# A change to a kernel

A Trainium2 kernel in Tile. Each change is traced through the code before it is run; then its result is given, and at the end why.

## The inputs

From the reference program:

~~~python
D_MODEL = 1024
BATCH = 1
SEQ = 2048
DEPTH = 1
D_MIX = D_MODEL
HEAD_DIM = 64
N_Q_HEADS = 8
N_KV_HEADS = 2
Q_PER_KV = N_Q_HEADS // N_KV_HEADS
D_ATTN = N_Q_HEADS * HEAD_DIM
D_CONV = D_MIX - D_ATTN
CONV_WIDTH = 31
WINDOW = 128
BLOCK = 128
N_BUCKETS = 32
MAX_EXACT = N_BUCKETS // 2
MAX_DISTANCE = 128
D_FF = int(math.ceil(8 * D_MODEL / 3 / 256) * 256)
EPS = 1e-6
D_Q = N_Q_HEADS * HEAD_DIM
D_KV = N_KV_HEADS * HEAD_DIM
D_IN = D_Q + 2 * D_KV + 2 * D_CONV
kernel_name = "hymba_conformer_swa_sink_hybrid"
_drawn_inputs = setup_inputs
def setup_inputs(seed: int = 0) -> dict:
    key = jax.random.key(seed)
    ks = jax.random.split(key, 20)
    f = jnp.float32
    nrm = lambda k, shp, sc: jax.random.normal(k, shp, f) * sc
    gain = lambda k, n: 1.0 + 0.05 * jax.random.normal(k, (n,), f)
    return {
        "x": jax.random.normal(ks[0], (BATCH, SEQ, D_MODEL), f),
        "mix_pre_g": gain(ks[1], D_MODEL),
        "mix_post_g": gain(ks[2], D_MODEL),
        "ffn_pre_g": gain(ks[3], D_MODEL),
        "ffn_post_g": gain(ks[4], D_MODEL),
        "w_in": nrm(ks[5], (D_MODEL, D_IN), D_MODEL ** -0.5),
        "conv_dw": nrm(ks[6], (CONV_WIDTH, D_CONV), CONV_WIDTH ** -0.5),
        "conv_dw_b": nrm(ks[7], (D_CONV,), 0.02),
        "conv_ln_g": gain(ks[8], D_CONV),
        "conv_ln_b": nrm(ks[9], (D_CONV,), 0.02),
        "w_conv_pw": nrm(ks[10], (D_CONV, D_CONV), D_CONV ** -0.5),
        "attn_sinks": nrm(ks[11], (N_Q_HEADS,), 0.5),
        "rel_bias": nrm(ks[12], (N_BUCKETS, N_Q_HEADS), 0.5),
        "w_out": nrm(ks[13], (D_MIX, D_MODEL), D_MIX ** -0.5),
        "w_gate": nrm(ks[14], (D_MODEL, D_FF), D_MODEL ** -0.5),
        "w_up": nrm(ks[15], (D_MODEL, D_FF), D_MODEL ** -0.5),
        "w_down": nrm(ks[16], (D_FF, D_MODEL), D_FF ** -0.5),
    }
def setup_inputs(seed=0):
    import zlib
    import numpy as np
    out = dict(_drawn_inputs(seed))
    spreads = {}
    factors = {'conv_ln_b': 3.676, 'attn_sinks': 8.0}
    for name, (base, spread) in spreads.items():
        noise = np.random.default_rng([zlib.crc32(name.encode()), seed]).standard_normal(out[name].shape)
        drawn = base * np.exp(spread * noise) if base else spread * noise
        out[name] = __import__('jax').numpy.asarray(drawn.astype(out[name].dtype))
    for name, factor in factors.items():
        out[name] = (out[name] * factor).astype(out[name].dtype)
    return out
~~~

## The kernel

This version passes the check below. Parts that the changes do not touch are left out, as marked.

~~~python
import math
from contextlib import ExitStack
import numpy as np
import concourse.bacc as bacc
import concourse.bass as bass
import concourse.tile as tile
from concourse import bass_utils, mybir
from concourse._compat import with_exitstack
from concourse.masks import make_identity
F32 = mybir.dt.float32
F32R = mybir.dt.float32r
BF16 = mybir.dt.bfloat16
I8 = mybir.dt.int8
I32 = mybir.dt.int32
AF = mybir.ActivationFunctionType
ALU = mybir.AluOpType
PSUM = bass.MemoryType.PSUM
DRAM = bass.MemoryType.DRAM
S = 2048
D = 1024
DFF = 2816
P = 128
T = 512
NT = S // T
KC = D // P
NF = DFF // P
TAPS = 31
HALO = TAPS - 1
EPS = 1e-6
NEG = -1e30
@with_exitstack
def layer_kernel(ctx, tc, x, xT, cols, rows, sinks, relb, onehot, w_in, w_four, w_pw, w_out, w_gate, w_up, w_down, out):
    nc = tc.nc
    ctx.enter_context(nc.allow_non_contiguous_dma(reason="broadcast and skewed constant loads"))
    cst = ctx.enter_context(tc.tile_pool(name="cst", bufs=1))
    sb = ctx.enter_context(tc.tile_pool(name="sb", bufs=1))
    ps = ctx.enter_context(tc.tile_pool(name="ps", bufs=1, space=PSUM))
    dr = ctx.enter_context(tc.tile_pool(name="dr", bufs=1, space=DRAM))
    uid = [0]
    lab = ["X0"]
    def nm(s):
        uid[0] += 1
        return f"{s}@{lab[0]}_{uid[0]}"
    BUFS = dict(x=4, p=4, wx=1, gb=2, hl=8, ql=4, chl=5, mid=4, mb=2, fa=4, at=2, fc=3, glu=2, g2=1, y2=1, yt=1, raw=2, w=6, vd=2)
    def t_(tag, shape, dt=F32):
        return sb.tile(list(shape), dt, tag=tag, name=nm(tag), bufs=BUFS[tag])
    def f4(tag, shape=(P, D)):
        return t_(tag, shape)
    def f2(tag, shape=(P, T)):
        return t_(tag, shape)
    def hl(tag):
        return t_(tag, (P, 2, T), F32R)
    def sm(n, dt=F32):
        kind = "A" if lab[0][0] == "G" else lab[0][0]
        return sb.tile([P, 8], dt, tag="sm" + kind, name=nm("sm"), bufs={"C": 8, "W": 4}.get(kind, 16))[:, 0:n]
    def bank(tag, bufs):
        return ps.tile([P, T], F32, tag=tag, name=nm(tag), bufs=bufs)
    mm = lambda: bank("mm", 4)
    tr = lambda: bank("tr", 3)
    ct = lambda: bank("ct", 1)
# ... lines 61 to 63 left out
    def dve(op):
        def emit(*args, **kw):
# ... lines 66 to 68 left out
            elif pace["main"] is not None and pace["main"] is not pace["tied"]:
                tc.add_manual_dep(
# ... lines 71 to 84 left out
    def mat(*args, **kw):
        r = nc.tensor.matmul(*args, **kw)
        if not inlane[0]:
            lead_pe[0] = r
        return r
    def tied(r):
        if lead_pe[0] is not None and lead_pe[0] is not r:
            after_first(lead_pe[0], r)
        return r
    later = []
    def defer(n, emit):
        later.append([n, emit])
    def run_later():
        for item in later:
            item[0] -= 1
        while later and later[0][0] <= 0:
            later.pop(0)[1]()
    def split_w(raw, tag, low=None, made=False, on_pool=True):
        w = tag if not isinstance(tag, str) else hl(tag)
        if made:
            nc.sync.dma_start(w[:, 1].bitcast(F32), low)
        act(w[:, 0], raw, AF.Copy)
        if not made:
            (ptt if on_pool else vtt)(w[:, 1], raw, w[:, 0].bitcast(F32), ALU.subtract)
            if low is not None:
                (nc.gpsimd if on_pool or lab[0][0] == "W" else nc.sync).dma_start(low, w[:, 1].bitcast(F32))
        return w
    def weight(src, low, made, raw=None, on_pool=True):
        if raw is None:
            raw = t_("raw", (P, 2, T))
            nc.sync.dma_start(raw, src)
        return [split_w(raw[:, n], "w", low[n], made, on_pool) for n in range(2)]
    def kweight(u, made, raw=None):
        hs = weight(w_in[u].rearrange("p (a b) -> p a b", a=2), lo_in[u], made, raw, False)
        return [(hs[k // 4][:, 0, (k % 4) * P : (k % 4 + 1) * P], hs[k // 4][:, 1, (k % 4) * P : (k % 4 + 1) * P]) for k in range(KC)]
    def rsqrt(ssq, n, mean_over, beside_taps=True):
        v = sm(n)
        y = sm(n)
        t = sm(n)
        vts(v, ssq, 1.0 / mean_over, EPS, ALU.mult, ALU.add)
        vts(y.bitcast(I32), v.bitcast(I32), 1, None, ALU.logical_shift_right)
        vts(y.bitcast(I32), y.bitcast(I32), -1, 0x5F3759DF, ALU.mult, ALU.add)
        for _ in range(3):
            if beside_taps:
                ptt(t, y, y, ALU.mult)
                ptt(t, t, v, ALU.mult)
                nc.gpsimd.tensor_scalar(t, t, -0.5, 1.5, ALU.mult, ALU.add)
                ptt(y, t, y, ALU.mult)
            else:
                vtt(t, y, y, ALU.mult)
                stt(t, v, -0.5, t, ALU.mult, ALU.mult)
                stt(y, t, 1.5, y, ALU.add, ALU.mult)
        return y
    def rsqrt_one(a, b, behind):
        v, y, w, vs = (sm(1) for _ in range(4))
        first = stt(v, a, EPS, b, ALU.add, ALU.add)
        if behind is not None:
            after_first(behind, first)
        vts(y.bitcast(I32), v.bitcast(I32), 1, None, ALU.logical_shift_right)
        vts(y.bitcast(I32), y.bitcast(I32), -1, 0x5F3759DF, ALU.mult, ALU.add)
        vts(vs, v, -(2.0**-13), None, ALU.mult)
        for f, d in ((v, -3.0), (v, -12.0), (vs, 3 * 2.0**-5)):
            stt(w, y, f, y, ALU.mult, ALU.mult)
            stt(y, w, d, y, ALU.add, ALU.mult)
        return y
    def after_first(first, r, how=mybir.DependencyClass.NoSync):
        tc.add_manual_dep(
            r.ins,
            first.ins.name,
            mybir.DependencyInfo(how, mybir.DependencyReason.DATA),
            reason="order",
        )
    def three(o, pairs, first=True, last=True):
        n = 3 * len(pairs)
        i = 0
        for (sh, sl), (mh, ml) in pairs:
            for a, b in ((sh, mh), (sh, ml), (sl, mh)):
                mat(o, a, b, start=first and i == 0, stop=last and i == n - 1)
                i += 1
    lo_in = dr.tile([2 * KC - 2, 2, P, T], F32, name="lo_in")
    lo_out = dr.tile([2, KC, P, T], F32, name="lo_out")
    ident = cst.tile([P, P], F32, name="ident")
    make_identity(nc, ident)
    NCOL = cols.shape[1]
    colt = cst.tile([P, NCOL], F32, name="colt")
    nc.sync.dma_start(colt, cols)
    junk = cst.tile([P, D], BF16, name="junk")
# ... lines 172 to 182 left out
    ones = cst.tile([P, 1], F32, name="ones")
# ... lines 184 to 192 left out
    lnh = cst.tile([P, 8], F32, name="lnh")
    vts(lnh, colt[:, 20:28], 0.5, None, ALU.mult)
    snk = cst.tile([P, 8], F32, name="snk")
    nc.sync.dma_start(snk, sinks.partition_broadcast(P))
    nsnk = cst.tile([P, 8], F32, name="nsnk")
    vts(nsnk, snk, -1.0, None, ALU.mult)
    mixT = dr.tile([KC, P, S], F32, name="mixT")
    h_scr = dr.tile([S, D], F32, name="h_scr")
    w_join = dr.tile([4, P, D], F32, name="w_join")
    neg = cst.tile([P, 1], F32, name="neg")
    nc.vector.memset(neg, NEG)
    upper = cst.tile([P, P], I8, name="upper")
# ... lines 205 to 208 left out
    kz = cst.tile([P, 2, P + T], F32R, name="kz")
    nc.gpsimd.memset(kz[:, :, 0:P].bitcast(F32), 0.0)
    vtok = cst.tile([P, 5, P], F32, name="vtok")
    glu_scr = dr.tile([4, P, S], F32, name="glu_scr")
    hn_scr = dr.tile([S, D], F32, name="hn_scr")
    y_scr = dr.tile([4, P, S], F32, name="y_scr")
# ... lines 215 to 217 left out
    def load_x(t):
        lab[0] = f"A{t}"
        xs = []
        for i in range(4):
            xt = f4("x", (P, 2, T))
            nc.sync.dma_start(xt, xT[2 * i : 2 * i + 2, :, t * T : (t + 1) * T].rearrange("c p t -> p c t"))
            xs.append(xt)
        started.add(f"x{t}")
        return [xs]
    rn = {}
    def row_norms(ts, tag):
        lab[0] = f"A{ts[0]}"
        n = 4 * len(ts)
        ssq = sm(n)
        for i in range(n):
            xt = f4(tag)
            r0 = ts[0] * T + i * P
            nc.sync.dma_start(xt, x[r0 : r0 + P])
            act(junk, xt, AF.Square, accum_out=ssq[:, i : i + 1])
        r = rsqrt(ssq, n, D)
        for j, t in enumerate(ts):
            rn[t] = r[:, 4 * j : 4 * j + 4]
    def sum_squares(t, xs):
        lab[0] = f"A{t}"
        acc = f2("gb")
        for i in range(4):
            sq = f4("wx", (P, 2, T))
            act(sq, xs[i], AF.Square)
            for j in range(2):
                if i == 0 and j == 0:
                    continue
                vtt(acc, sq[:, 0] if i == 0 else acc, sq[:, j], ALU.add)
        return acc
    def norm_x(t, xs, acc):
        lab[0] = f"A{t}"
        bank_of = mm if t else ct
# ... lines 254 to 287 left out
    def stage_a(t, hn, done_with, hooks, post=None):
        L = f"A{t}"
        lab[0] = L
        rb = None
        def proj(u, bank_of=mm):
            raw = None
            if post and u in (6, 7):
                if u == 6:
                    early_raw.append(t_("yt", (P, 2, 2, T)))
                raw = early_raw[0][:, u - 6]
                nc.sync.dma_start(raw, w_in[u].rearrange("p (a b) -> p a b", a=2))
            w = kweight(u, t > 0, raw)
            o = bank_of()
            for k in range(KC):
                three(o, [(w[k], (hn[k][:, 0], hn[k][:, 1]))], k == 0, k == KC - 1)
            return o
# ... lines 304 to 325 left out
        def step(u):
            if u in hooks:
                hooks[u]()
            lab[0] = L
# ... lines 330 to 411 left out
    def stage_b(t):
        L = f"B{t}"
        q = qs[t]
        def freed(r):
            done_.append(r)
# ... lines 417 to 474 left out
        def back(b):
# ... lines 476 to 482 left out
            for g in range(2):
# ... lines 484 to 488 left out
                for i in range(4):
                    nc.tensor.transpose(o[:, i * P : (i + 1) * P], pr[:, 4 * g + i], ident)
                freed(act(pg[:, 1], o, AF.Copy))
                if not first:
# ... lines 493 to 500 left out
                    )
                pt.append(pg)
                yield 0.9
            yield YP
            lab[0] = L
            o = tr()
            lead = None
            for kb in (1,) if first else (0, 1):
                for g in (1, 0):
                    sl = slice(64 * g, 64 * g + 64)
                    r = mat(o[sl], vtok[:, b + 1, sl] if kb else vd[:, sl], pt[g][:, kb], start=first or kb == 0, stop=kb == 1)
                    if lead is None:
                        lead = r
                        pq = tc.cur_priority
# ... lines 515 to 525 left out
        live = {}
        def scores():
            for b in range(4):
                yield from front(b)
                if 0 < b < 3:
                    yield from back(b - 1)
        def rest():
            yield from back(2)
            yield YC
            yield from back(3)
        return scores(), rest()
    def conv_in(t, c):
        n = T if t < 2 else 2 * T
        g = (t_("glu", (P, 544)) if t < 2 else t_("g2", (P, HALO + 2 * T)))[:, 0 : HALO + n]
        if t == 0:
            nc.vector.memset(g[:, 0:HALO], 0.0)
            nc.sync.dma_start(g[:, HALO:], glu_scr[c, :, 0:T])
        else:
            nc.sync.dma_start(g, glu_scr[c, :, t * T - HALO : t * T + n])
        y = f2("fc") if t < 2 and c % 2 else t_("y2", (P, 2 * T))[:, 0:n]
        vts(y, g[:, 0:n], dwh[:, c, 0:1], dwb[:, c : c + 1], ALU.mult, ALU.add)
        return g, y
    def turner(yts, ycs, bank_of):
        def turn(c):
            b = bank_of()
            for s in range(4):
                nc.tensor.transpose(b[:, s * P : (s + 1) * P], ycs[c][:, s * P : (s + 1) * P], ident)
            n = 4 // len(yts)
            for i, yt in enumerate(yts):
                act(yt[:, :, c * P : (c + 1) * P], b[:, i * n * P : (i + 1) * n * P].rearrange("p (s c) -> p s c", c=P), AF.Copy)
        return turn
    def stage_taps(t):
        L = f"C{t}"
        n = T if t < 2 else 2 * T
        for c in range(4):
            while f"g{t if t < 2 else 3}{c}" not in started:
                yield None
            lab[0] = L
            g, y = conv_in(t, c)
            for j in range(1, TAPS):
                stt(y, g[:, j : j + n], dwh[:, c, j : j + 1], y, ALU.mult, ALU.add)
                yield 0.68 if t < 2 else 1.28
                lab[0] = L
            nc.sync.dma_start(y_scr[c, :, t * T : t * T + n], y)
            yield 0.68
    def stage_tail(t, bank_of=ct, sink=None, held=lambda c: False):
        L = f"C{t}"
        lab[0] = L
        if sink:
            yts = [t_("mid", (P, 2, 4 * P)) for _ in range(2)]
        else:
            yts = [t_("yt", (P, 4, 4 * P))]
        ycs = []
        turn = turner(yts, ycs, bank_of)
        ahead, step_, rest_, back_ = PACE[t > 1]
        def load(c):
            lab[0] = L
            if c < 4:
                ycs.append(f2("at" if sink else "fc"))
                nc.sync.dma_start(ycs[c], y_scr[c, :, t * T : (t + 1) * T])
        if ahead:
            load(0)
            yield ahead
        for c in range(4):
            load(c + 1 if ahead else c)
            turn(c)
            yield step_
        lab[0] = L
        rows_ = [yt[:, s] for yt in yts for s in range(yt.shape[1])]
        mv = sm(8).rearrange("p (s a) -> p s a", a=2)
        for s in range(4):
            st = sm(6)
            nc.vector.bn_stats(st, rows_[s])
            nc.vector.bn_aggr(mv[:, s], st)
        r = rsqrt(mv[:, :, 1], 4, 1.0, False)
        nmr = sm(4)
        stt(nmr, mv[:, :, 0], -1.0, r, ALU.mult, ALU.mult)
        yield rest_
        lab[0] = L
        for s in range(4):
            act(rows_[s], rows_[s], AF.Identity, scale=r[:, s : s + 1], bias=nmr[:, s : s + 1])
        for c in range(4):
            b = bank_of()
            for s in range(4):
                nc.tensor.transpose(b[:, s * P : (s + 1) * P], rows_[s][:, c * P : (c + 1) * P], ident)
            th = f2("fc")
            act(th, b, AF.Tanh, scale=lnh[:, c : c + 1], bias=lnh[:, 4 + c : 5 + c])
            v = f2("fc")
            act(v, b, AF.Identity, scale=ln_g[:, c : c + 1], bias=ln_b[:, c : c + 1])
            stt(v, th, 1.0, v, ALU.add, ALU.mult)
            nc.sync.dma_start(mixT[4 + c, :, t * T : (t + 1) * T], v)
            started.add(f"v{t}{c}")
            while held(c):
                yield None
            if sink:
                sink(c, v)
            yield back_
            lab[0] = L
    spare = []
    def spare_tile():
        if not spare:
            spare.append(t_("mb", (P, 2, T)))
        return spare[0]
    def stage_join():
# ... lines 630 to 633 left out
        def load(i):
            if i < len(srcs):
                lab[0] = "J0"
                raws[i] = spare_tile() if i % 2 else f4("wx", (P, 2, T))
                nc.sync.dma_start(raws[i], srcs[i])
        load(0)
# ... lines 640 to 642 left out
        for k in range(4):
            for n in range(2):
                lab[0] = "J0"
                right.append(split_w(raws[k][:, n], "mid" if k < 2 else "chl", on_pool=False))
            yield JS
            load(k + 2)
            yield JS
        for mp in range(2):
# ... lines 651 to 654 left out
            for m in range(2):
                for n in range(2):
                    lab[0] = "J0"
                    o = ct()
                    three(o, [((left[m][:, 0, k], left[m][:, 1, k]), (right[2 * k + n][:, 0], right[2 * k + n][:, 1])) for k in range(4)])
                    z = f2("fa")
# ... lines 661 to 665 left out
    def stage_x():
        lab[0] = "X0"
        rel = cst.tile([32, 8], F32, name="rel")
# ... lines 669 to 675 left out
        b_scr = dr.tile([8, 2 * P], F32, name="b_scr")
# ... lines 677 to 695 left out
    def ss(s):
        return slice((s % 4) * P, (s % 4 + 1) * P)
    def block_half(acc, units, n, first, L, bank_of, s0=0):
        cs = slice(n * T, (n + 1) * T)
        for i in range(len(acc)):
            s = i + s0
            lab[0] = L
            o = bank_of()
            three(o, [((a[s // 4][:, 0, ss(s)], a[s // 4][:, 1, ss(s)]), (w[:, 0], w[:, 1])) for a, w in units])
            if first:
                act(acc[i][:, cs], o, AF.Copy)
            else:
                vtt(acc[i][:, cs], acc[i][:, cs], o, ALU.add)
            yield 0.65 * len(units)
    def load_gb(row):
        gb = []
        for n in range(2):
            t = f2("gb")
            nc.sync.dma_start(t, rows[row, n * T : (n + 1) * T].partition_broadcast(P))
            gb.append(t)
        return gb
    def post_scale(acc, gb, r):
        for n in range(2):
            cs = slice(n * T, (n + 1) * T)
            tied(stt(acc[:, cs], acc[:, cs], r, gb[n], ALU.mult, ALU.mult))
    def stage_w(w, spill, G, atag, htag, mtag, bank_of, norm=None):
        L = f"W{w}"
        lab[0] = L
        acc = [f4(atag) for _ in range(4)]
        def operand(m):
            a = hl(htag)
            act(a[:, 0], m, AF.Copy)
            vtt(a[:, 1], m, a[:, 0].bitcast(F32), ALU.subtract)
            return [a]
        def acts(gi, ms=None):
            return [operand(m) for m in ms or load(gi)]
        stage = spare_tile() if w == 1 else None
        def load(gi):
            ms = []
            pair_ = stage if w else t_("wx", (P, 2, T)) if gi == 0 else None
            for c in range(G * gi, G * gi + G):
                ms.append(pair_[:, c % 2] if pair_ is not None else f2(mtag))
                nc.sync.dma_start(ms[-1], mixT[c, :, w * T : (w + 1) * T])
            return ms
# ... lines 740 to 744 left out
        for gi in range(KC // G):
            aa = nxt
            for n in range(2):
                lab[0] = L
                more = gi + 1 < KC // G
                if n == 0 and more:
                    if G * gi + G == 4:
                        ld.until(f"C{w}")
                        lab[0] = L
                    rows_next = load(gi + 1)
# ... lines 755 to 757 left out
                ws = weight(src[:, :, n * T : (n + 1) * T].rearrange("c p t -> p c t"),
                            lo_out[n, 2 * gi : 2 * gi + 2], w > 0, on_pool=False)
                yield from block_half(acc, list(zip(aa, ws)), n, gi == 0, L, bank_of)
        last = norm_w(w, spill, acc, mtag)
        if norm:
            norm(last)
        else:
            yield from last
    def row_sums(ws, ma):
        n0, n1 = [slice(w * T, (w + 1) * T) for w in ws]
        def sums(c, a22):
            lab[0] = f"W{ws[0]}"
            a, b = [t_("chl", (P, 2, T)) for _ in range(2)]
            nc.sync.dma_start(a, mixT[c::4, :, n0].rearrange("j p t -> p j t"))
            nc.sync.dma_start(b[:, 0], mixT[c, :, n1])
            (a11, a12), (a21, s3) = [(t[:, 0], t[:, 1]) for t in (a, b)]
            for to, o, p_, op, q_ in ((1, s3, a11, ALU.subtract, a21), (2, a21, a21, ALU.add, a22),
                                      (0, a11, a21, ALU.subtract, a11), (3, a12, a12, ALU.subtract, a11)):
                vtt(o, p_, q_, op)
                nc.sync.dma_start(ma[to, c], o)
        return sums
    def stage_v(ws, ma, mb_, accs, gbs):
        L = f"W{ws[0]}"
# ... lines 781 to 783 left out
        steps = [(ty, c) for ty in range(7) for c in range(4)]
        rawa, rawb, opsd = {}, {}, {}
        def left(ty, c):
            if ty < 2:
                return mixT[4 * ty + c : 4 * ty + c + 2, :, cols_[0]]
            if ty == 4:
                return mixT[4 + c : 6 + c, :, cols_[1]]
            return ma[{2: 0, 3: 1, 5: 2, 6: 3}[ty], c : c + 2]
        def right(ty, c):
            if ty in (0, 1, 6):
                return (w_join if ty else w_out)[c : c + 2, :, n1 if ty == 6 else n0]
            return mb_[{2: 1, 3: 2, 4: 3, 5: 0}[ty], c : c + 2]
        def load(h):
            if 2 * h < len(steps):
                lab[0] = L
                rb = t_("raw", (P, 2, T))
                nc.sync.dma_start(rb, right(*steps[2 * h]).rearrange("j p t -> p j t"))
                ra = (t_("g2", (P, HALO + 2 * T)) if h % 2 else t_("y2", (P, 2 * T)))[:, 0 : 2 * T].rearrange("p (j t) -> p j t", j=2)
                nc.sync.dma_start(ra, left(*steps[2 * h]).rearrange("j p t -> p j t"))
                for j in range(2):
                    rawa[2 * h + j], rawb[2 * h + j] = ra[:, j], rb[:, j]
        def split(i):
            if i < len(steps):
                lab[0] = L
                b = split_f(rawb[i], hl("w"))
                lo(rawb.pop(i), b, False)
                a = split_f(rawa[i], hl("ql"))
                lo(rawa.pop(i), a, False)
                opsd[i] = a, b
        def after(ty, b):
            lab[0] = L
            o = banks[b]
            (c11, c12), (c21, c22) = [(acc[b][:, n0], acc[b][:, n1]) for acc in accs]
            u1, u2 = c21, c12
            if ty == 0:
                act(u1, o, AF.Copy)
            elif ty == 1:
                nc.vector.tensor_copy(c11, o)
                act(o, u1, AF.Copy)
            elif ty == 2:
# ... lines 824 to 830 left out
                vtt(c22, c22, o, ALU.add)
            else:
                act(c12, o, AF.Copy)
        def begin():
            load(0)
            load(1)
            yield 8.0
            for i in range(3):
                split(i)
                yield 1.0
        def go():
            load(2)
            yield 3.0
            lab[0] = L
            banks.extend([tr(), tr(), tr(), ct()])
            for acc, tag in zip(accs, ("mid", "chl")):
                acc += [f4(tag) for _ in range(4)]
            for i, (ty, c) in enumerate(steps):
                split(i + 3)
                if i % 2 == 0:
                    load(i // 2 + 3)
                if i == len(steps) - 4:
                    lab[0] = L
                    gbs.extend(load_gb(0))
                for b in range(4):
                    lab[0] = L
                    a, w = opsd[i]
                    ah, al = a[:, 0, ss(b)], a[:, 1, ss(b)]
                    for z, (p_, q_) in enumerate(((ah, w[:, 0]), (ah, w[:, 1]), (al, w[:, 0]))):
                        mat(banks[b], p_, q_, start=i == 0 and z == 0, stop=c == 3 and z == 2, skip_group_check=True)
                    if c == 3:
                        after(ty, b)
                    yield 0.69
                del opsd[i]
        return begin(), go()
    def norm_w(w, spill, acc, mtag, gb=None):
        L = f"W{w}"
        lab[0] = L
        gb = gb or load_gb(0)
        ssq = sm(4)
        xts = []
        if w > 1:
            for s in range(4):
                xts.append(f4("w"))
                nc.sync.dma_start(xts[s], x[w * T + s * P : w * T + (s + 1) * P])
        for s in range(4):
            act(junk, acc[s], AF.Square, accum_out=ssq[:, s : s + 1])
            yield 0.5
            lab[0] = L
        r = rsqrt(ssq, 4, D, False)
        yield 3
        lab[0] = L
        ssq2 = sm(4)
        for s in range(4):
            lab[0] = L
            post_scale(acc[s], gb, r[:, s : s + 1])
            r0 = w * T + s * P
            if xts:
                vtt(acc[s], xts[s], acc[s], ALU.add)
            elif s == (2 if mtag == "fa" else 0):
                xt = f4("wx")
                nc.sync.dma_start(xt, x[r0 : r0 + P])
                vtt(acc[s], xt, acc[s], ALU.add)
            else:
                for n in range(2):
                    cs = slice(n * T, (n + 1) * T)
                    xt = f2(mtag if s == 1 else "fa")
                    nc.sync.dma_start(xt, x[r0 : r0 + P, cs])
                    vtt(acc[s][:, cs], xt, acc[s][:, cs], ALU.add)
            nc.sync.dma_start(h_scr[r0 : r0 + P], acc[s])
            act(junk, acc[s], AF.Square, accum_out=ssq2[:, s : s + 1])
            if s == 2:
                flags.add("root")
            yield 5.0 if w < 2 else 3.5
        lab[0] = L
        r2 = rsqrt(ssq2, 4, D, False)
        yield 3
        flags.discard("root")
        lab[0] = L
        for s in range(4):
            act(acc[s], acc[s], AF.Copy, scale=r2[:, s : s + 1])
        if spill:
            yield 2.0
            lab[0] = L
            for s in range(4):
                r0 = w * T + s * P
                nc.sync.dma_start(hn_scr[r0 : r0 + P], acc[s])
        yield 0.1
        hns[w] = acc
    hns = {}
    def load_cols(w, k, tag):
        t = f2(tag, (P, 4, P))
        nc.sync.dma_start(t, hn_scr[w * T : (w + 1) * T, k * P : (k + 1) * P].rearrange("(s p) c -> p s c", p=P))
        return t
    def split_f(x, w):
        act(w[:, 0], x, AF.Copy)
        return w
    def lo(x, w, on_pool):
        (ptt if on_pool else vtt)(w[:, 1], x, w[:, 0].bitcast(F32), ALU.subtract)
    OPTAG = {
        0: dict(B11=["x"] * 4, B21=["hl"] * 4, T1=["mid", "mid", "mb", "mb"], T2=["ql"] * 4, T3=["p"] * 4,
                T4=["yt", "yt", "mid", "mid"], B22=["hl"] * 4),
        2: dict(B11=["ql"] * 4, B21=["mid"] * 4, T1=["hl"] * 4, T2=["hl"] * 4, T3=["x"] * 4,
                T4=["yt", "yt", "mb", "mb"], B22=["p"] * 4),
    }
    COLTAG = {0: ["fc", "at", "fc", "at"], 2: ["fc", "at", "fc", "at"]}
    def turned(w, k, bank_of, tag):
        c = load_cols(w, k, tag)
        b = bank_of()
        for s in range(4):
            nc.tensor.transpose(b[:, s * P : (s + 1) * P], c[:, s], ident)
        return b
    def op_tile(ws, ops, n, k, spare):
        tag = OPTAG[ws[0]][n][k]
        if tag == "yt":
            if "yt" not in spare:
                spare["yt"] = t_("yt", (P, 2, 2, T), F32R)
            w = spare["yt"][:, k]
        else:
            w = hl(tag)
        ops.setdefault(n, []).append(w)
        return w
    def stage_h_plain(ws, ops, n, off):
        L = f"H{ws[0]}"
        for k in range(4):
            lab[0] = L
            b = turned(ws[0], k + off, tr if ws[0] else ct, COLTAG[ws[0]][k] if ws[0] else "fa")
            u = (t_("g2", (P, HALO + 2 * T)) if k % 2 else t_("y2", (P, 2 * T)))[:, 0:T] if ws[0] else t_("chl", (P, 2, T))[:, 0]
            act(u, b, AF.Copy, scale=g_ffn[:, k + off : k + off + 1])
            nc.scalar.dma_start(hT[ws[0] // 2][k + off], u)
            o = op_tile(ws, ops, n, k, {})
            act(o[:, 0], u, AF.Copy)
            lo(u, o, False)
            yield 2.0
    def stage_h_sums(ws, ops):
        L = f"H{ws[0]}"
        spare = {}
        for k in range(4):
            lab[0] = L
            ct_ = COLTAG[ws[0]]
            g1, g2 = g_ffn[:, k : k + 1], g_ffn[:, k + 4 : k + 5]
            own = t_("chl", (P, 2, T))
            nc.sync.dma_start(own, hT[ws[0] // 2][k :: 4].rearrange("j p t -> p j t"))
            own = own[:, 0], own[:, 1]
            b12 = turned(ws[1], k, tr, ct_[2])
            b22 = turned(ws[1], k + 4, tr, ct_[3])
            r = t_("chl", (P, 2, T))
            t = t_("chl", (P, 2, T))
            act(r[:, 1], b12, AF.Copy, scale=g1)
            b = op_tile(ws, ops, "B22", k, spare)
            act(b[:, 0], b22, AF.Copy, scale=g2)
            yield 1.5
            lab[0] = L
            stt(r[:, 0], b12, g1, own[0], ALU.mult, ALU.subtract)
            stt(t[:, 0], b22, g2, r[:, 0], ALU.mult, ALU.subtract)
            stt(r[:, 1], b22, g2, r[:, 1], ALU.mult, ALU.subtract)
            stt(b[:, 1], b22, g2, b[:, 0].bitcast(F32), ALU.mult, ALU.subtract)
            vtt(t[:, 1], own[1], t[:, 0], ALU.subtract)
            yield 3
            for n, x in (("T1", r[:, 0]), ("T2", t[:, 0]), ("T3", r[:, 1]), ("T4", t[:, 1])):
                lab[0] = L
                o = op_tile(ws, ops, n, k, spare)
                act(o[:, 0], x, AF.Copy)
                lo(x, o, False)
                yield 0.8
    STEPS = [("A", "A11", "B11"), ("C", "S1", "T1"), ("B", "S2", "T2"), ("A", "A12", "B21"),
             ("B", "S3", "T3"), ("C", "S4", "B22"), ("B", "A22", "T4")]
    MATS = [(src, pr) for pr in range(NF // 2) for src in (w_gate, w_up)]
    def product(o, w, op, first):
        n = 0
        for k in range(4):
            ks = slice(k * P, (k + 1) * P)
            for a, b in ((0, 0), (0, 1), (1, 0)):
                mat(o, w[:, a, ks], op[k][:, b], start=first and n == 0, stop=n == 11, skip_group_check=not first)
                n += 1
    def stage_pre(ws, ops, mid, keep):
        PRE, two = PRES[ws[0]], TWO[ws[0]]
        L = f"F{ws[0]}"
# ... lines 1009 to 1012 left out
        def load(q):
            if q < len(seq) and q % 2 == 0:
                lab[0] = L
                m, half = seq[q]
                raw = t_("raw", (P, 2, T))
                for j in range(2):
                    src, pr = MATS[m + j]
                    nc.sync.dma_start(raw[:, j], src[2 * pr][:, half * T : (half + 1) * T])
                    raws[q + j] = raw[:, j]
        def stored(q):
            return q == len(seq) or q < len(seq) and seq[q][1] and seq[q][0] < two
        def fetch(q):
            if stored(q):
                lab[0] = L
                kept[q] = f2("gb")
                nc.sync.dma_start(kept[q], keep[seq[q][0] if q < len(seq) else 0])
        def split(q):
            if q < len(seq):
                lab[0] = L
                raw = raws.pop(q)
                wops[q] = split_f(raw, hl("w"))
                lo(raw, wops[q], False)
        def seed(q):
            if q < len(seq) and stored(q):
                lab[0] = L
                seeded[seq[q][0]] = mm()
                act(seeded[seq[q][0]], kept.pop(q), AF.Copy)
# ... lines 1040 to 1074 left out
    def stage_p1(ws, ops, mid, keep):
        PRE = PRES[ws[0]]
        L = f"F{ws[0]}"
# ... lines 1078 to 1082 left out
        def loads(m):
            if m < len(MATS):
                lab[0] = L
                src, pr = MATS[m]
                r0 = t_("raw", (P, 2, T))
                nc.sync.dma_start(r0, src[2 * pr].rearrange("p (a b) -> p a b", a=2))
                r1 = t_("chl", (P, 2, T))
                nc.sync.dma_start(r1, src[2 * pr + 1].rearrange("p (a b) -> p a b", a=2))
                raws[m] = dict(A11=r0[:, 0], A12=r0[:, 1], A21=r1[:, 0], A22=r1[:, 1])
        def sums(m):
            if m < len(MATS):
                lab[0] = L
                r = raws[m]
                s12 = t_("chl", (P, 2, T))
                r["S1"], r["S2"] = s12[:, 0], s12[:, 1]
                vtt(r["S1"], r["A21"], r["A22"], ALU.add)
                vtt(r["S2"], r["S1"], r["A11"], ALU.subtract)
                s34 = t_("chl", (P, 2, T))
                r["S3"], r["S4"] = s34[:, 0], s34[:, 1]
                vtt(r["S3"], r["A11"], r["A21"], ALU.subtract)
                vtt(r["S4"], r["A12"], r["S2"], ALU.subtract)
        wops = {}
        kept = {}
        def split(q):
            if q < len(todo):
                m, j, i, n = todo[q]
                lab[0] = L
                wops[q] = split_f(raws[m][STEPS[i][1]], hl("w"))
                lo(raws[m][STEPS[i][1]], wops[q], ws[0] and i in POOL_LO)
        def fetch(m):
            if m < PRE:
                lab[0] = L
                kept[m] = t_("glu", (P, 544))[:, 0:T]
                nc.sync.dma_start(kept[m], keep[m])
# ... lines 1117 to 1206 left out
    def quarters(lo_, hi_):
        return [w[:, n * T : (n + 1) * T] for w in (lo_, hi_) for n in range(2)]
    def finish(L, gb, jobs, pool=True):
        lab[0] = L
        n_ = len(jobs)
        ssq = sm(4)
        for j, (rows_, halves) in enumerate(jobs):
# ... lines 1214 to 1220 left out
        for j, (rows_, halves) in enumerate(jobs):
# ... lines 1222 to 1229 left out
    def stage_p2(ws, am, td, last=False):
        L = f"G{ws[0]}"
# ... lines 1232 to 1235 left out
        rawa, rawb, opsd = {}, {}, {}
        LAST = 6 if last else 0
        nn = len(steps) - LAST
        def source(ty, pr):
            if ty in (0, 1, 6):
                n = ty == 6
                return w_down[2 * pr + (ty > 0), :, n * T : (n + 1) * T]
            return td[{2: 1, 3: 2, 4: 3, 5: 0}[ty], pr]
# ... lines 1244 to 1261 left out
        def split(i):
            if i < len(steps):
                lab[0] = L
                b = split_f(rawb[i], hl(("ql" if i >= len(steps) - 4 else "w") if last else "hl"))
                lo(rawb.pop(i), b, False)
                if last and i == len(steps) - 2:
                    rest.append(t_("yt", (P, 2, 2, T), F32R))
                a = split_f(rawa[i], rest[0][:, i % 2] if last and i >= len(steps) - 2 else hl("hl"))
                lo(rawa.pop(i), a, False)
                opsd[i] = a, b
        def chain(i, b, start, stop):
            a, w = opsd[i]
            ah, al = a[:, 0, ss(b)], a[:, 1, ss(b)]
            for z, (p_, q_) in enumerate(((ah, w[:, 0]), (ah, w[:, 1]), (al, w[:, 0]))):
                mat(banks[b], p_, q_, start=start and z == 0, stop=stop and z == 2, skip_group_check=True)
        kept = {}
        def home(name, tag, b):
            if (name, b // 2) not in kept:
                kept[name, b // 2] = f4(tag, (P, 2, T))
            return kept[name, b // 2][:, b % 2]
        def copy(b, o, src):
            if b % 2:
                act(o, src, AF.Copy)
            else:
                nc.vector.tensor_copy(o, src)
        sse = sm(4) if last else None
        gbs = []
        def rows_of(b, odd):
            r0 = ws[odd] * T + b * P
            return slice(r0, r0 + P)
        def scale_even(h):
            for b in (2 * h, 2 * h + 1):
                lab[0] = L
                c = home("c11", "x", b)
                act(junk[:, 0:T], c, AF.Square, scale=D**-0.5, accum_out=sse[:, b : b + 1])
                ptt(c, c, gbs[0], ALU.mult)
                yield 4.0
# ... lines 1299 to 1336 left out
        N = 3 if last else 2
# ... lines 1338 to 1382 left out
    clk = [0.0]
    def since(lane, name, dt):
        return name in lane.done and clk[0] >= lane.done[name] + dt
    class Lane:
        def __init__(self, rate, lag):
            self.lag = lag
            self.rate = rate
            self.rates = {}
            self.items = []
            self.credit = 0.0
            self.done = {}
            self.hold = lambda: False
        def add(self, name, gen, needs=None):
            self.items.append((name, gen, needs))
        def pump(self, dt):
# ... lines 1398 to 1400 left out
            while self.items and self.credit > 0:
# ... lines 1402 to 1418 left out
                inlane[0] = False
        def until(self, name):
            while name not in self.done:
                assert self.items, name
                n, gen, needs = self.items[0]
                assert not needs or needs(), n
                was = inlane[0]
                inlane[0] = True
                for c in gen:
                    assert c is not None
                inlane[0] = was
                self.done[n] = clk[0]
                self.items.pop(0)
    RC0, RC1, RC2, RC3, RW0, RW, RB, LC = 0.7, 1.1, 0.35, 0.9, 1.7, 1.25, 0.8, 100
    TAPS0 = 6
    NWARM = 9
    FILL = (1, 1, 1, 0, 0, 0, 0, 0)
    CS = 10
    YC = 3
    YP = 1.5
    PACE = (0, 0.5, 12, 2), (9.0, 2.5, 14, 3.5)
    RT = 0.47
    NS = 12
    AHEAD = 3
    PRES = {0: 20, 2: 16}
    TWO = {0: 0, 2: 0}
    POOL_LO = (3, 6)
    PRE_S0, PRE_S2 = 22, 16
    H1, H2, H3, H4 = 0, 4, 7, 11
    NH = 24
    EARLY = 12
    JL, JS = 10, 2
    lb = Lane(RB, 0)
    lc = Lane(RC0, LC)
    lw = Lane(RW0, 0)
    lf = Lane(1.2, 0)
    lh = Lane(1.2, 0)
# ... lines 1456 to 1458 left out
    lh.rates = {"N1": 1.2, "S0": 0.9, "B11.2": 0.8, "S2": 0.9}
    lc.rates = {"T0": RC0, "T1": RC1, "T2": RC2}
    lw.rates = {"W0": RW0, "V0": 2.0, "C2": 1.0, "V": RW}
    ld.rates = {"C3": 1.0}
    def run(gen):
        for c in gen:
            clk[0] += c
            for lane in lanes:
                lane.pump(c)
    def mark(gen, name):
        for c in gen:
            yield c
            started.add(name)
    lb.add("X", stage_x(), lambda: "x1" in started)
    lw.add("W0", stage_w(0, True, 2, "x", "hl", "fa", mm), lambda: "A3" in started and "J" in ld.done)
    TGA = [["hl"] * 8, ["mid"] * 4 + ["chl"] * 4, ["hl"] * 8, ["mid"] * 4 + ["hl"] * 4]
    xa = {}
    warm = ct()
    for _ in range(NWARM):
        mat(warm[:, 0:P], ident, ident, start=True, stop=True)
    hn_a = {0: split_x(0, x0, None, range(KC))}
    for t in range(3):
        lc.add(f"T{t}", stage_taps(t))
    ld.add("J", stage_join(), lambda: "A2" in started)
    for t in range(2):
        ld.add(f"C{t}", stage_tail(t), lambda t=t: since(lc, f"T{t}", CS))
    for t in range(NT):
        hooks = {}
        if t + 1 < NT:
            def h1(t=t + 1):
                xa[t] = load_x(t)
            def h3(t=t + 1):
                xa[t][2] = next(xa[t][2])
            def h4(t=t + 1):
                hn_a[t] = split_x(t, xa[t][0], xa[t][2], range(4))
            def pair_of(i, t=t + 1):
                hn_a.setdefault(t, [])
                hn_a[t] += split_x(t, xa[t][0], xa[t][2], range(2 * i, 2 * i + 2))
            def h0(t=t + 1):
                row_norms([t] if t == 1 else [2, 3], "p" if t == 1 else "hl")
            def h2(t=t + 1):
                xa[t] += [rn[t], norm_x(t, xa[t][0], rn[t])]
                next(xa[t][2])
# ... lines 1502 to 1507 left out
            if t < 2:
                hooks.update({(9 if t == 0 else 8) + i: lambda i=i, f=pair_of: f(i) for i in range(4)})
        run(mark(stage_a(t, hn_a[t], (lambda n: lb.until(f"{n}{t-1}")) if t else (lambda n: None), hooks,
                         None if t else norm_x(0, x0, sum_squares(0, x0))), f"A{t}"))
        for n, part in zip((f"S{t}", f"B{t}"), stage_b(t)):
            lb.add(n, part)
        if t == 2:
            hn_a[t + 1] += split_x(t + 1, xa[t + 1][0], xa[t + 1][2], range(4, KC))
    lw.until("W0")
    mids = [dr.tile([7, NF // 2, P, T], F32, name=f"mids{i}") for i in range(2)]
    hT = [dr.tile([KC, P, T], F32, name=f"hT{i}") for i in range(2)]
    td = dr.tile([4, NF // 2, P, T], F32, name="td")
    keeps = [dr.tile([PRES[2 * i], P, T], F32, name=f"keeps{i}") for i in range(2)]
    ws, ops = (0, 1), {}
    for n, off in (("B11", 0), ("B21", 4)):
        lh.add(n + ".0", stage_h_plain(ws, ops, n, off), lambda: since(lw, "W0", NH))
    run(stage_w(1, True, 2, "mid", "hl", "fc", mm, norm=lambda g: lh.add("N1", g)))
    lc.rates["T2"] = RC3
    lc.hold = lambda: "root" in flags or f"P0.{PRE_S0}" in started and "S0" not in lh.done
    lh.add("S0", stage_h_sums(ws, ops), lambda: f"P0.{PRE_S0}" in started and "B3" in lb.done)
    run(stage_pre(ws, ops, mids[0], keeps[0]))
    vs = [dr.tile([4, 4, P, T], F32, name=f"vs{i}") for i in range(2)]
    todo = [(quarters(w_down[2 * i], w_down[2 * i + 1]), td, i) for i in range(NF // 2)]
    todo += [(quarters(w_out[i], w_join[i]), vs[1], i) for i in range(4)]
    lt.add("TS", stage_tsums(todo, "G0"))
    lc.rates["T2"] = RC2
    run(stage_p1(ws, ops, mids[0], keeps[0]))
    lt.until("TS")
    ws, ops = (2, 3), {}
    accs, gbv = ([], []), []
    over = lambda: since(lc, "T2", CS)
    v0, v1 = stage_v(ws, *vs, accs, gbv)
    lw.add("V0", v0, over)
    lw.add("C2", stage_tail(2))
    ld.add("C3", stage_tail(3, tr, row_sums(ws, vs[0]), lambda c: f"v2{c}" not in started), over)
    lw.add("V", v1, lambda: "C3" in ld.done)
    for w in ws:
        lw.add(f"N{w}", norm_w(w, True, accs[w - 2], None, gbv))
    lh.add("B11.2", stage_h_plain(ws, ops, "B11", 0), lambda: since(lw, "N2", NS))
    lh.add("B21.2", stage_h_plain(ws, ops, "B21", 4))
    run(stage_p2((0, 1), mids[0], td))
    lw.until("N3")
    lh.add("S2", stage_h_sums(ws, ops), lambda: f"P2.{PRE_S2}" in started and since(lw, "N3", NS))
    run(stage_pre(ws, ops, mids[1], keeps[1]))
    lf.until("E0.3")
    run(stage_p1(ws, ops, mids[1], keeps[1]))
    run(stage_p2(ws, mids[1], td, True))
def _bucket_onehot():
    d = np.arange(P)
    df = np.maximum(d, 1).astype(np.float32)
    large = 16 + (np.log(df / np.float32(16)) / np.float32(math.log(8)) * np.float32(16)).astype(np.int32)
    bucket = np.where(d < 16, d, np.minimum(large, 31))
    oh = np.zeros((32, 2 * P), np.float32)
    i = np.arange(2 * P - 1)
    oh[bucket[(P - 1 - i) % P], i] = 1.0
    return oh
def kernel(x, mix_pre_g, mix_post_g, ffn_pre_g, ffn_post_g, w_in, conv_dw, conv_dw_b,
           conv_ln_g, conv_ln_b, w_conv_pw, attn_sinks, rel_bias, w_out,
           w_gate, w_up, w_down):
    f = lambda a: np.asarray(a)
    cc = np.ascontiguousarray
    col = lambda a, n: f(a).reshape(n, P).T
    cols = cc(np.concatenate([
        col(mix_pre_g, 8), col(ffn_pre_g, 8), col(conv_dw_b, 4), col(conv_ln_g, 4), col(conv_ln_b, 4),
# ... lines 1572 to 1577 left out
    units += [512 + ar, 640 + ar]
    pair = lambda i: np.concatenate([64 * i + np.arange(64), 64 * (4 + i) + np.arange(64)])
    units += [pair(i) for i in range(4)]
    wi = f(w_in)[:, np.concatenate(units)]
    def kblocks(w):
        n = w.shape[1] // P
        return cc(w.reshape(-1, P, n, P).transpose(2, 1, 0, 3).reshape(n, P, -1))
# ... lines 1585 to 1603 left out
    aps = [nc.dram_tensor(n, a.shape, F32, kind="ExternalInput").ap() for n, a in args]
    out = nc.dram_tensor("out", (S, D), F32, kind="ExternalOutput").ap()
    with tile.TileContext(nc, schedule_with_timeline_sim=True) as tc:
        layer_kernel(tc, *aps, out)
    nc.finalize()
# ... lines 1609 to 1611 left out
~~~

## The check

Each version is built for the chip and then run in the instruction-level simulator with its race detector on. The run must end, and the outputs must be finite and agree with the reference within bounds. A version can fail by a data race, a semaphore race, a deadlock, NaN or inf, wrong values, a read of memory that it has not written, or a refusal by the build. The simulator fills memory that was never written with NaN and refuses most reads of bytes that still belong to an earlier tile. Tile gives a tile its slot at its first write; tiles of one tag take their slots in the order in which the code first writes them, while other ready work may be reordered; a deadlock over slots is found when the kernel is built.

## Change 1, to the kernel above

~~~diff
--- before.py
+++ after.py
@@ -805,7 +805,7 @@
         def split(i):
             if i < len(steps):
                 lab[0] = L
-                b = split_f(rawb[i], hl("w"))
+                b = split_f(rawb[i], hl("mid"))
                 lo(rawb.pop(i), b, False)
                 a = split_f(rawa[i], hl("ql"))
                 lo(rawa.pop(i), a, False)
@@ -843,7 +843,7 @@
             yield 3.0
             lab[0] = L
             banks.extend([tr(), tr(), tr(), ct()])
-            for acc, tag in zip(accs, ("mid", "chl")):
+            for acc, tag in zip(accs, ("w", "chl")):
                 acc += [f4(tag) for _ in range(4)]
             for i, (ty, c) in enumerate(steps):
                 split(i + 3)
@@ -869,10 +869,12 @@
         gb = gb or load_gb(0)
         ssq = sm(4)
         xts = []
-        if w > 1:
-            for s in range(4):
-                xts.append(f4("w"))
+        def row(s):
+            if w > 1 and s < 4:
+                xts.append(f4("w" if w == 2 and s > 1 else "raw"))
                 nc.sync.dma_start(xts[s], x[w * T + s * P : w * T + (s + 1) * P])
+        for s in range(4 if w == 2 else 2):
+            row(s)
         for s in range(4):
             act(junk, acc[s], AF.Square, accum_out=ssq[:, s : s + 1])
             yield 0.5
@@ -887,6 +889,7 @@
             r0 = w * T + s * P
             if xts:
                 vtt(acc[s], xts[s], acc[s], ALU.add)
+                row(len(xts))
             elif s == (2 if mtag == "fa" else 0):
                 xt = f4("wx")
                 nc.sync.dma_start(xt, x[r0 : r0 + P])
@@ -901,7 +904,7 @@
             act(junk, acc[s], AF.Square, accum_out=ssq2[:, s : s + 1])
             if s == 2:
                 flags.add("root")
-            yield 5.0 if w < 2 else 3.5
+            yield 3.5 if w == 2 else 5.0
         lab[0] = L
         r2 = rsqrt(ssq2, 4, D, False)
         yield 3
@@ -934,11 +937,11 @@
                 T4=["yt", "yt", "mb", "mb"], B22=["p"] * 4),
     }
     COLTAG = {0: ["fc", "at", "fc", "at"], 2: ["fc", "at", "fc", "at"]}
-    def turned(w, k, bank_of, tag):
-        c = load_cols(w, k, tag)
+    def turned(w, k, bank_of, tag, rows_=None):
+        c = load_cols(w, k, tag) if rows_ is None else None
         b = bank_of()
         for s in range(4):
-            nc.tensor.transpose(b[:, s * P : (s + 1) * P], c[:, s], ident)
+            nc.tensor.transpose(b[:, s * P : (s + 1) * P], c[:, s] if c is not None else rows_[s][:, k * P : (k + 1) * P], ident)
         return b
     def op_tile(ws, ops, n, k, spare):
         tag = OPTAG[ws[0]][n][k]
@@ -954,7 +957,7 @@
         L = f"H{ws[0]}"
         for k in range(4):
             lab[0] = L
-            b = turned(ws[0], k + off, tr if ws[0] else ct, COLTAG[ws[0]][k] if ws[0] else "fa")
+            b = turned(ws[0], k + off, tr if ws[0] else ct, "fa", hns[ws[0]] if ws[0] else None)
             u = (t_("g2", (P, HALO + 2 * T)) if k % 2 else t_("y2", (P, 2 * T)))[:, 0:T] if ws[0] else t_("chl", (P, 2, T))[:, 0]
             act(u, b, AF.Copy, scale=g_ffn[:, k + off : k + off + 1])
             nc.scalar.dma_start(hT[ws[0] // 2][k + off], u)
@@ -1542,8 +1545,8 @@
     ld.add("C3", stage_tail(3, tr, row_sums(ws, vs[0]), lambda c: f"v2{c}" not in started), over)
     lw.add("V", v1, lambda: "C3" in ld.done)
     for w in ws:
-        lw.add(f"N{w}", norm_w(w, True, accs[w - 2], None, gbv))
-    lh.add("B11.2", stage_h_plain(ws, ops, "B11", 0), lambda: since(lw, "N2", NS))
+        lw.add(f"N{w}", norm_w(w, w == 3, accs[w - 2], None, gbv))
+    lh.add("B11.2", stage_h_plain(ws, ops, "B11", 0), lambda: since(lw, "N2", 1))
     lh.add("B21.2", stage_h_plain(ws, ops, "B21", 4))
     run(stage_p2((0, 1), mids[0], td))
     lw.until("N3")
~~~

### Trace

1. Hunks in order.
- `stage_v.split`: the right operand `b` moves from tag `w` (6 slots) to `mid` (4 slots).
- `go`: `accs[0]`, four `[P, D]` fp32 tiles, moves from `mid` to `w`; `accs[1]` stays on `chl` (5).
- `norm_w`: x rows load through `row(s)`. For w = 2 the tags are `raw, raw, w, w`, all loaded first. For w = 3 all four are `raw` (2 slots), two loaded first.
- `row(len(xts))` follows each add.
- The pacing yield for w = 3 becomes 5.0.
- `turned` can transpose from `rows_` in SBUF.
- `stage_h_plain` passes `hns[2]` for `ws = (2, 3)`.
- N2 no longer spills to `hn_scr`, and `B11.2` starts 1 after N2 instead of 12.

2. Space. `hl` tiles (2 × 512 × 4), `f4` tiles (1024 × 4) and `raw` tiles are all 4096 bytes per partition, so no tag grows.

3. Who still reads `hn_scr` rows 1024 to 1535 (w = 2)? The printed reader is `load_cols`, through `turned`. `stage_h_plain` for ws[0] = 2 now skips it, because `c` is None. `stage_h_sums` calls `turned(ws[1], ...)`, so w = 3, and `norm_w(3, True, ...)` spills rows 1536 to 2047. For ws[0] = 0, `rows_` is None and the tag is `"fa"` as before. Each printed read of `hn_scr` has a writer.

4. Values in the new `turned`. The old source `c[:, s]` held `hn_scr[w*T + s*P + p, k*P + c]`, written from `acc[s]`. The new source is `acc[s][:, k*P:(k+1)*P]` after `act(acc[s], acc[s], AF.Copy, scale=r2...)`. For k + off = 7 it takes columns 896 to 1023 of 1024. It is an fp32 SBUF operand with fp32 `ident`, legal for TensorE. `hns[w] = acc` is the last line of `norm_w`, and `since(lw, "N2", 1)` needs N2 done, so `hns[2]` is set before the first use.

5. Does `mid` hold the operands of `stage_v`? `begin` splits 0, 1, 2. At trip i, `split(i + 3)` precedes the matmuls of step i, so operands i to i+3 are live: four tiles. At i = 0 these are 0 to 3. At i = 10, operand 13 takes the slot of operand 9, whose matmuls were written in trip 9. At i = 24, `split(27)` is the last. This matches the `ql` operand (4 slots), which follows the same count.

6. The other printed user of `mid` in that window is `stage_tail(3, tr, row_sums...)`, with `yts = [t_("mid", ...) for _ in range(2)]`. V0 and C3 both open on `over`, so three operands and two `yts` make five tiles on four slots. Operands 0 to 2 are read by the matmuls in `go`, which are written only after `"C3" in ld.done`. The outcome depends on the order of first writes.

7. That order, from pacing. `begin` yields 8.0, then 1.0 after each split, at rate 2.0, so the splits fall near clock 4, 4.5 and 5. For t = 3, `PACE[1]` gives `ahead` = 9.0 at rate 1.0, and `turn(0)`, which first writes both `yts`, falls near clock 9. The credit arithmetic in `pump` and the list of lanes are left out. Under either order the count decides: neither `yts` tile is released before the last back-transposes of C3.

8. Order A, operands first. `b0, b1, b2` take three slots and `yts[0]` takes the fourth. `yts[1]` needs a release.
- `yts[0]` is read by `transpose(b[...], rows_[s][:, c*P:...], ident)` for c = 0 to 3. These follow `rsqrt(mv[:, :, 1], 4, ...)` over all four rows, and rows 2 and 3 live in `yts[1]`. So `yts[0]` cannot free before `yts[1]` is written.
- `b0` is read by step (0, 0), which uses `left(0, 0)` from `mixT[0:2, :, cols_[0]]` and `right` from `w_out`; neither needs C3's data.

9. Can step (0, 0) run ahead of C3? It needs `banks[0..3]` = `tr, tr, tr, ct`, and operand `b0` frees only after all four banks are written. C3 uses `bank_of=tr`, with eight `tr` tiles written in code before `go`'s three. Tiles of one tag are first written in code order, so `banks[0]` waits for C3's tile in `turn(1)` and for its four back-transpose banks. Those back-transposes read `rows_[2]` and `rows_[3]` in `yts[1]`. The cycle is: `yts[1]` needs a `mid` slot, that slot needs `b0` freed, `b0` needs `banks[0]`, `banks[0]` comes after C3's last `tr` tile, and that tile needs `yts[1]`. In order A the slot cycle closes.

10. Order B, `yts` first. Both `yts` and `b0, b1` fill the four slots, and `b2` waits until C3 finishes and frees `yts`. C3 needs `v2{c}`, and `at`, `fc` and `chl` tiles that `b2` does not hold. This order has no cycle. It requires `turn(0)` to be written before `split(2)`. The printed numbers put `split(2)` near clock 5 and `turn(0)` near clock 9. C3 also waits on `held(c)` for C2, which sits behind V0 in `lw`, but that gate comes after `turn(0)`. The printed pacing therefore gives order A. Credit stored in `ld` while it waits would change this only if it reached `ld` and not `lw`; those lines are left out.

11. Tag `w` (6 slots). `accs[0]` takes four and N2's rows 2 and 3 take two. The rows free at `vtt(acc[s], xts[s], acc[s], ALU.add)`; the accumulators free after `B21.2`'s transposes. `stage_p2` with `last=False` uses `hl`. `stage_pre` takes `hl("w")` after `lw.until("N3")` and has two free slots until `B21.2` is written. A shortfall there is possible but later, and its deciding lines are left out.

12. Tag `raw` (2 slots). For w = 3, `row(2)` is written after the add that frees `xts[0]`, and `row(3)` after the add of `xts[1]`; `row(4)` fails `s < 4`. For w = 2, `len(xts)` is 4, so nothing is added. The earlier `raw` tiles of `stage_v.load` are read by splits written before N2. The count fits the two slots unless `stage_p2`'s unprinted loads hold `raw`.

13. Weighing. Data flow and space close at steps 2 to 4. The first fault is step 9: three prefetched operands plus two `yts` need five `mid` slots out of four, and the `tr` order ties their release to C3. It rests on the pacing estimate of steps 7 and 10, which the printed rates support by a margin of about 4 clock units. The `w` pressure of step 11 ranks below it. The forecast is a slot deadlock found at build.

Verdict before the run: it deadlocks (chance of passing: 27 in 100).

### Result

The version deadlocked.

~~~text
DeadlockException: Deadlock detected!
Tile wx@G0_2031_11983 (needed by I-11984, InstDMACopy from kernel.py::1226) is waiting for a slot of tag 'wx' of pool 'sb' (bufs=1); all of that tag's slots are held by wx@G0_2030_11973.
Tile raw@W2_1733_10121 (needed by I-10122, InstDMACopy from kernel.py::800) is waiting for a slot of tag 'raw' of pool 'sb' (bufs=2); all of that tag's slots are held by raw@W2_1572_9389, raw@W2_1713_10079.
Tile mid@C3_1575_9394 (needed by I-9452, InstActivation from kernel.py::555) is waiting for a slot of tag 'mid' of pool 'sb' (bufs=4); all of that tag's slots are held by mid@C3_1574_9393, mid@W2_1577_9403, mid@W2_1579_9412, mid@W2_1581_9418.
Tile tr@C3_1603_9527 (needed by I-9528, InstMatmult from kernel.py::552) is waiting for a slot of tag 'tr' of pool 'ps' (bufs=3); all of that tag's slots are held by tr@C3_1590_9446, tr@C3_1594_9470, tr@C3_1600_9502.
If the tiles on a line above must be live at the same time, raise bufs= for their tag or give some of them another tag.
  line 1609, in kernel: with tile.TileContext(nc, schedule_with_timeline_sim=True) as tc:
~~~

## Trying a fix

Steps 6 to 9 found it: `mid` (4 slots) is held by `mid@C3_1574_9393`, the first of `yts`, and the operands `mid@W2_1577_9403`, `mid@W2_1579_9412`, `mid@W2_1581_9418`, so `mid@C3_1575_9394`, the second, has none. The pair needs slots that the operands do not use.

~~~diff
--- before.py
+++ after.py
@@ -573,5 +573,5 @@
         lab[0] = L
         if sink:
-            yts = [t_("mid", (P, 2, 4 * P)) for _ in range(2)]
+            yts = [t_("w", (P, 2, 4 * P)) for _ in range(2)]
         else:
             yts = [t_("yt", (P, 4, 4 * P))]
~~~

Only C3 passes `sink`, so only its pair moves. Its 4096-byte tiles fit tag `w`, which step operands have left; with four accumulators they make six of six, and rows 2 and 3 of N2 come after the pair is freed. `mid` then holds just the four operands of `stage_v`. The risk is a hidden second shortage: `raw` shared with left-out loads, or `w` in `stage_pre` while `hns[2]` still holds four slots. Both look milder than the cured cycle. Chance of passing: 75 in 100.

The patched version passed the check.

The run confirms the cure in the check; the patched version was not run on a chip. The patch cures the fault by giving `yts` slots that `stage_v`'s operands do not use, and adds no wait in the code. It undoes no line of the change; it gives up the two spare `w` slots beside the four accumulators while `yts` lives. The forecast's risks for `raw` and `w`, guesses at left-out lines, did not show.

## Why change 1 failed

What decides is the check's rule that a tile gets its slot at its first write, with the tiles of one tag first written in code order. A slot frees only after its tile's last use, so a ring of such waits cannot be reordered away. Before the change the operands were on `w`, and the `mid` accumulators `accs[0]` were first written in `go`, after C3.

On a chip. The build stops while the instructions are being ordered, so no program exists and nothing reaches a chip.

The trace in hindsight. Step 9 decided the case, on the five tiles and four slots that step 6 counted; both hold.

One sentence of step 7, "Under either order the count decides", goes too far: by steps 6 and 10 order B has the same five tiles on four slots and no cycle, so the order of first writes decides.

Steps 7 and 10 rested on the left-out `pump`. The holders in the message, three operands and one `yts` tile, settle that doubt for order A.

Steps 11 and 12 also rested on left-out lines. The patched version keeps `accs[0]` on `w` and the x rows on `raw` and `w` as the change set them, and it passes, so neither shortage deadlocks it.

To carry over. When a change moves prefetched operands onto another pool tag, count them together with every tile of that tag that a concurrent stage holds. If the sum exceeds `bufs`, check whether every holder's release waits, by its data or through another shared tag such as a PSUM bank tag, on the tile left without a slot.
